# Layer-1 weight cast schedule, half-slot casts, placement of the conv staging buffer, and lead of the next tile's input preparation in the output-projection loops

A Trainium2 kernel in raw Bass for eight cores, reviewed for correctness before it was run.

## The reference

~~~python
import jax, jax.numpy as jnp
from jax import lax
import numpy as np
D_MODEL = 2048
BATCH = 16
SEQ = 2048
DEPTH = 2
WIDTH_POOL = D_MODEL // 4
WIDTH_CONV = (3 * D_MODEL) // 8
WIDTH_SGU = D_MODEL - WIDTH_POOL - WIDTH_CONV
POOL_WINDOWS = (2, 4, 8, 16)
N_POOL_GROUPS = len(POOL_WINDOWS)
POOL_GROUP_DIM = WIDTH_POOL // N_POOL_GROUPS
CONV_WIDTH = 31
N_SGU_HEADS = 6
SGU_HEAD_DIM = WIDTH_SGU // N_SGU_HEADS
CHUNK = 128
D_FF = 4 * D_MODEL
IN_WIDTH = WIDTH_POOL + 2 * WIDTH_CONV + 2 * WIDTH_SGU
N_MOD = 6
LN_EPS = 1e-5
ALPHA = (2.0 * DEPTH) ** 0.25
BETA = (8.0 * DEPTH) ** -0.25
MOD_INIT = 0.5
kernel_name = 'hybrid_pool_conv_sgu_deepnorm_block'
def _layer_norm(x, g, b):
    xf = x.astype(jnp.float32)
    mu = jnp.mean(xf, axis=-1, keepdims=True)
    var = jnp.mean(jnp.square(xf - mu), axis=-1, keepdims=True)
    y = (xf - mu) * lax.rsqrt(var + LN_EPS)
    return (y * g.astype(jnp.float32) + b.astype(jnp.float32)).astype(x.dtype)
def _causal_mean_minus_self(a, window):
    S = a.shape[1]
    af = a.astype(jnp.float32)
    cs = jnp.cumsum(af, axis=1)
    lagged = jnp.pad(cs, ((0, 0), (window, 0), (0, 0)))[:, :S]
    count = jnp.minimum(jnp.arange(1, S + 1, dtype=jnp.float32), float(window))
    mean = (cs - lagged) / count[None, :, None]
    return (mean - af).astype(a.dtype)
def _pool_mixer(a, w_grp, ls):
    B, S, _ = a.shape
    a = a.reshape(B, S, N_POOL_GROUPS, POOL_GROUP_DIM)
    pooled = jnp.stack([_causal_mean_minus_self(a[:, :, g], w) for g, w in enumerate(POOL_WINDOWS)], axis=2)
    y = jnp.einsum('bsgc,gcd->bsgd', pooled, w_grp)
    return y.reshape(B, S, WIDTH_POOL) * ls
def _conv_module(val, gate, conv_w, conv_b, ln_g, ln_b):
    h = val * jax.nn.sigmoid(gate)
    h = lax.conv_general_dilated(
        h, conv_w[:, None, :].astype(h.dtype), window_strides=(1,),
        padding=[(CONV_WIDTH - 1, 0)],
        dimension_numbers=('NWC', 'WIO', 'NWC'),
        feature_group_count=WIDTH_CONV) + conv_b
    h = _layer_norm(h, ln_g, ln_b)
    return jax.nn.silu(h)
def _sgu(z, w_s, b_s, ln_g, ln_b):
    z = jax.nn.gelu(z, approximate=False)
    u, v = jnp.split(z, 2, axis=-1)
    v = _layer_norm(v, ln_g, ln_b)
    B, S, _ = v.shape
    n_chunks = S // CHUNK
    v = v.reshape(B, n_chunks, CHUNK, N_SGU_HEADS, SGU_HEAD_DIM)
    mask = jnp.tril(jnp.ones((CHUNK, CHUNK), dtype=w_s.dtype))
    v = jnp.einsum('hts,bnshd->bnthd', w_s * mask, v) + b_s.T[:, :, None]
    return u * v.reshape(B, S, WIDTH_SGU)
def setup_inputs(seed: int = 0) -> dict:
    key = jax.random.key(seed)
    ks = jax.random.split(key, 24)
    f32 = jnp.float32
    nrm = lambda k, shape, s: jax.random.normal(k, shape, f32) * s
    L, D = DEPTH, D_MODEL
    return {
        'x': nrm(ks[0], (BATCH, SEQ, D), 1.0),
        'c': nrm(ks[1], (BATCH, D), 1.0),
        'w_mod': nrm(ks[2], (L, D, N_MOD * D), MOD_INIT * D ** -0.5),
        'b_mod': nrm(ks[3], (L, N_MOD * D), 0.02),
        'w_in': nrm(ks[4], (L, D, IN_WIDTH), D ** -0.5),
        'w_pool': nrm(ks[5], (L, N_POOL_GROUPS, POOL_GROUP_DIM, POOL_GROUP_DIM), POOL_GROUP_DIM ** -0.5),
        'ls_pool': 1.0 + nrm(ks[6], (L, WIDTH_POOL), 0.02),
        'conv_w': nrm(ks[7], (L, CONV_WIDTH, WIDTH_CONV), CONV_WIDTH ** -0.5),
        'conv_b': nrm(ks[8], (L, WIDTH_CONV), 0.02),
        'ln_conv_g': 1.0 + nrm(ks[9], (L, WIDTH_CONV), 0.02),
        'ln_conv_b': nrm(ks[10], (L, WIDTH_CONV), 0.02),
        'w_sgu': nrm(ks[11], (L, N_SGU_HEADS, CHUNK, CHUNK), CHUNK ** -0.5),
        'b_sgu': 1.0 + nrm(ks[12], (L, N_SGU_HEADS, CHUNK), 0.02),
        'ln_sgu_g': 1.0 + nrm(ks[13], (L, WIDTH_SGU), 0.02),
        'ln_sgu_b': nrm(ks[14], (L, WIDTH_SGU), 0.02),
        'w_out': nrm(ks[15], (L, D, D), BETA * D ** -0.5),
        'ln_mix_g': 1.0 + nrm(ks[16], (L, D), 0.02),
        'ln_mix_b': nrm(ks[17], (L, D), 0.02),
        'w_ff1': nrm(ks[18], (L, D, D_FF), D ** -0.5),
        'w_ff2': nrm(ks[19], (L, D_FF, D), BETA * D_FF ** -0.5),
        'ln_ff_g': 1.0 + nrm(ks[20], (L, D), 0.02),
        'ln_ff_b': nrm(ks[21], (L, D), 0.02),
    }
def reference(x, c, w_mod, b_mod, w_in, w_pool, ls_pool, conv_w, conv_b, ln_conv_g, ln_conv_b,
              w_sgu, b_sgu, ln_sgu_g, ln_sgu_b, w_out, ln_mix_g, ln_mix_b,
              w_ff1, w_ff2, ln_ff_g, ln_ff_b):
    c_act = jax.nn.silu(c)
    split_at = [WIDTH_POOL, WIDTH_POOL + WIDTH_CONV, WIDTH_POOL + 2 * WIDTH_CONV]
    for l in range(DEPTH):
        mod = c_act @ w_mod[l] + b_mod[l]
        sh_m, sc_m, g_m, sh_f, sc_f, g_f = [m[:, None, :] for m in jnp.split(mod, N_MOD, axis=-1)]
        h = x * (1.0 + sc_m) + sh_m
        p = h @ w_in[l]
        a, val, gate, z = jnp.split(p, split_at, axis=-1)
        y_pool = _pool_mixer(a, w_pool[l], ls_pool[l])
        y_conv = _conv_module(val, gate, conv_w[l], conv_b[l], ln_conv_g[l], ln_conv_b[l])
        y_sgu = _sgu(z, w_sgu[l], b_sgu[l], ln_sgu_g[l], ln_sgu_b[l])
        y = jnp.concatenate([y_pool, y_conv, y_sgu], axis=-1) @ w_out[l]
        x = _layer_norm(ALPHA * x + g_m * y, ln_mix_g[l], ln_mix_b[l])
        h = x * (1.0 + sc_f) + sh_f
        f = jnp.square(jax.nn.relu(h @ w_ff1[l])) @ w_ff2[l]
        x = _layer_norm(ALPHA * x + g_f * f, ln_ff_g[l], ln_ff_b[l])
    return x
~~~

## The kernel before

This version passed the check below.

Parts that the change does not touch are left out, as marked.

~~~python
import numpy as np
import concourse.bass as bass
import concourse.mybir as mybir
from concourse.bass_utils import run_bass_kernel_spmd
from contextlib import ExitStack
F32 = mybir.dt.float32
BF16 = mybir.dt.bfloat16
U8 = mybir.dt.uint8
I32 = mybir.dt.int32
F32R = mybir.dt.float32r
AF = mybir.ActivationFunctionType
ALU = mybir.AluOpType
D = 2048
KC = 16
T = 512
L_ALL = 2
SEQ = 2048
NSLOT = 44
SLOTE = 8192
ALPHA = (2.0 * L_ALL) ** 0.25
EPS = 1e-5
EPSM = EPS / (ALPHA * ALPHA)
NCORES = 8
NGC = 192
NTILE = 8
NR = 6
PHASES = [("M", 0), ("F", 0), ("M", 1), ("F", 1)]
# ... lines 28 to 50 left out
class K:
    def __init__(self, nc, es):
        self.nc, self.es = nc, es
        self.eng = {}
        for name, h in (("pe", nc.tensor), ("act", nc.scalar), ("dve", nc.vector),
                        ("pool", nc.gpsimd), ("sp", nc.sync)):
            self.eng[name] = Eng(h, self.newsem("e_" + name), is_pe=(name == "pe"))
    def newsem(self, name):
        return Sem(self.es.enter_context(self.nc.semaphore(name)))
    def _waits(self, E, reads, writes):
        deps = {}
        def add(tk):
            s, v = tk
            if deps.get(s, 0) < v:
                deps[s] = v
        for R in reads:
            for O in R.overlaps():
                if O.w is not None:
                    add(O.w)
        for R in writes:
            for O in R.overlaps():
                if O.w is not None:
                    add(O.w)
                for tk in O.r.items():
                    add(tk)
        for s, v in deps.items():
            if s is E.sem and E.is_pe:
                continue
            if E.known.get(s, 0) >= v:
                continue
            E.h.wait_ge(s.h, v)
            E.known[s] = v
    def op(self, eng, fn, reads=(), writes=(), inc=True):
        E = self.eng[eng]
# ... lines 85 to 90 left out
        for R in reads:
            if R.r.get(E.sem, 0) < v:
                R.r[E.sem] = v
        for R in writes:
# ... lines 95 to 97 left out
    def dma(self, q, out, in_, reads, writes, sem, **kw):
        E = self.eng[q]
# ... lines 100 to 109 left out
    def dmas(self, q, pairs, reads, writes, sem):
        E = self.eng[q]
# ... lines 112 to 117 left out
        for R in writes:
            R.w = (sem, sem.count)
            R.r = {}
class Buf:
    def __init__(self, arena_ap, lo, nbytes, name):
        self.a, self.lo, self.nbytes, self.name = arena_ap, lo, nbytes, name
        self.reg = Region("sb", lo, lo + nbytes, name)
        self._subs = {}
    def v(self, dt, lo=0, n=None):
        esz = 4 if dt in (F32, I32, F32R) else (2 if dt == BF16 else 1)
        if n is None:
            n = (self.nbytes - lo) // esz
        return self.a[:, self.lo + lo:self.lo + lo + n * esz].bitcast(dt)
    def sub(self, lo, nbytes):
        key = (lo, nbytes)
        if key not in self._subs:
            self._subs[key] = Region("sb", self.lo + lo, self.lo + lo + nbytes, f"{self.name}[{lo}]")
        return self._subs[key]
NMS = 12
SLOT_COLS = [8192, 8192, 8192, 6144, 6144, 8192, 8192, 4096] + [8192] * 36
MOD_AFTER = {"M": [0, 2, 5, 6], "F": [15, 18, 21, 24]}
def _mod_plan():
    plan = {("M", 0, 0): [8, 9, 10, 11]}
    for t in range(6):
        plan[("M", 0, 1 + t)] = [12 + 2 * t, 13 + 2 * t]
    for t in range(6):
        plan[("F", 0, 2 + t)] = [24 + 4 * t + i for i in range(4)]
    return plan
def _cast_plan():
    plan, keep = {}, {}
    f0 = [NMS + s for s in range(32)]
    pre = f0[3::8]
    for i, g in enumerate(pre):
        plan[("M", 0, 2 + i)] = [g]
    for i, g in enumerate(g for g in f0 if g not in pre):
        keep[g] = (0, 1, 1, 2, 2, 3, 3)[i % 7]
    l1 = [NSLOT + s for s in range(NSLOT)]
    for ph, l, ti, n in [("F", 0, 3, 2)] + [("F", 0, t, 6) for t in range(4, 8)] + [("M", 1, t, 2) for t in range(8)]:
        plan[(ph, l, ti)], l1 = l1[:n], l1[n:]
    for g in list(range(NMS)) + l1:
        keep[g] = 0
    return plan, keep
def build_program():
    nc = bass.Bass("TRN2", target_bir_lowering=False)
    ntok = NTILE * T
    def dram(name, shape, dt, kind):
        return nc.dram_tensor(name, shape, dt, kind=kind).ap()
    x_d = dram("x", [ntok, D], F32, "ExternalInput")
    y_d = dram("y", [ntok, D], F32, "ExternalOutput")
    wsl_d = dram("wsl", [L_ALL * NSLOT * 128, SLOTE], F32, "ExternalInput")
    wmod_d = dram("wmod", [NGC // 4 * 128, 8192], F32, "ExternalInput")
    bmod_d = dram("bmod", [128, NGC], F32, "ExternalInput")
    c2_d = dram("c2", [128, 32], F32, "ExternalInput")
    NPP = L_ALL * (24 * 8 + 6 * 3 + 4 + 16 * 4 + 12)
    pp_d = dram("pp", [128, NPP], F32, "ExternalInput")
    bsr_d = dram("bsr", [L_ALL, 6 * 128], F32, "ExternalInput")
    wp_d = dram("wp", [128, L_ALL * 4 * 128], F32, "ExternalInput")
    wst_d = dram("wst", [128, L_ALL * 6 * 128], F32, "ExternalInput")
    wb_d = dram("wb", [L_ALL * NSLOT * 128, SLOTE], BF16, "Internal")
    HW = 32 + SEQ
    hb_d = dram("hb", [L_ALL * 2 * 6 * 128, HW], BF16, "Internal")
    xs_d = [None] + [dram(f"xs{i}", [NTILE * 128, KC * T], F32, "Internal") for i in range(1, 4)]
    Region._all = {}
    es = ExitStack()
    with es:
        k = K(nc, es)
        ARENA = 212800
        arena_t = es.enter_context(nc.sbuf_tensor("arena", [128, ARENA], U8))
        arena = arena_t[:, :]
        psum_t = es.enter_context(nc.psum_tensor("ps", [128, 8 * 512], F32))
        psum = psum_t[:, :]
# ... lines 189 to 191 left out
        def nextbank():
            i = rr[0] % 6
            rr[0] += 1
            return banks[i], bank_r[i]
        SUMB, SQB = 6, 7
        cur = [0]
        def alloc(name, nbytes):
            lo = (cur[0] + 63) // 64 * 64
            cur[0] = lo + nbytes
            assert cur[0] <= ARENA, (name, cur[0])
            return Buf(arena, lo, nbytes, name)
        HT = alloc("hT", 16384)
        PRE = alloc("pre", 32768)
        U0 = (cur[0] + 63) // 64 * 64
        cur[0] = U0 + 65536
        WR = [alloc(f"wr{i}", 8192) for i in range(NR)]
        uo = [U0]
        def ualloc(name, nbytes):
            lo = (uo[0] + 63) // 64 * 64
            uo[0] = lo + nbytes
            assert uo[0] <= U0 + 65536, (name, uo[0] - U0)
            return Buf(arena, lo, nbytes, name)
        YT = ualloc("yT", 16384)
        AT = ualloc("aT", 2 * 528 * 4)
        PT = ualloc("ptmp", 2 * 528 * 4)
        NR4 = 6
        R4 = Buf(arena, PRE.lo, NR4 * 4352, "r4")
        HC = Buf(arena, PT.lo, 3 * 1024, "hcT")
        VLN = Buf(arena, AT.lo, 4 * 768 * 2, "vln")
        assert PT.lo + PT.nbytes - AT.lo >= 4 * 768 * 2
        VG = Buf(arena, PRE.lo + 6 * 2048, 4 * 768 * 4, "vg")
        XT = [ualloc(f"xt{i}", 2048) for i in range(7)]
        XB = ualloc("xb", 4 * 2048)
        CW = ualloc("cw", 24 * 8 * 32 * 2)
        WMT = ualloc("wmt", 6 * 128 * 2)
        WPB = ualloc("wpb", 4 * 128 * 2)
        B2 = ualloc("b2", 6 * 128 * 4)
        WST32 = Buf(arena, XB.lo, 3072, "wst32")
        BSR = Buf(arena, XB.lo + 3072, 3072, "bsr")
        WP32 = Buf(arena, XB.lo + 6144, 2048, "wp32")
        H1 = Buf(arena, U0, 65536, "h1T")
        WMB = [Buf(arena, PRE.lo, 16384, "wmb0"), Buf(arena, PRE.lo + 16384, 16384, "wmb1"), HT]
        XN = WR[0:4]
        XI = alloc("xi", 4 * 2048)
        XR = alloc("xr", 4 * 2048)
        XO = alloc("xo", 2 * 2048)
        ACC = alloc("acc", 2 * 2048)
        ONE32 = alloc("one32", 512)
        TMPA = alloc("tmpa", 2048)
        FT = alloc("ft", 2 * 2048)
        XT += [alloc(f"xt{i}", 2048) for i in range(7, 10)]
        SQT = FT
        ID32 = alloc("id32", 512)
        I4 = alloc("i4", 128)
        ONEB = alloc("oneb", 256)
        PP = alloc("pp", NPP * 4)
        MOD2 = alloc("mod2", NGC * 2 * 4)
        DER = alloc("der", 4 * L_ALL * 32 * 4)
        INVC = alloc("invc", 4 * 16 * 4)
        AHALO = alloc("ahalo", 4 * 16 * 4)
        SMALL = alloc("small", 512)
        EPSB = alloc("eps", 16)
        BMD = alloc("bmd", NGC * 4)
        CSTAT = alloc("cstat", KC * 32 * 2)
        C2 = Buf(arena, FT.lo, 128, "c2")
        ONESF = ONE32
        IOTA = Buf(arena, FT.lo + 1024, 64, "iota")
        IOTF = Buf(arena, FT.lo + 1088, 64, "iotf")
        XT += [Buf(arena, b.lo + i * 2048, 2048, f"xt{b.name}{i}") for b in (XR, XO) for i in range(b.nbytes // 2048)]
        assert len(XT) == KC
        ppo = {}
        o = 0
        for nm, n in (("convw", 24 * 8), ("convb", 6), ("lncg", 6), ("lncb", 6), ("ls", 4),
                      ("lnmg", 16), ("lnmb", 16), ("lnfg", 16), ("lnfb", 16), ("sgg", 6), ("sgb", 6)):
            ppo[nm] = (o, n)
            o += L_ALL * n
        assert o == NPP
        def ppv(nm, l, i0=0, n=1):
            o, per = ppo[nm]
# ... lines 271 to 284 left out
        r4sem = [k.newsem(f"r4_{i}") for i in range(NR4)]
        R_slot = {(g, h): Region("d_wb", 2 * g + h, 2 * g + h + 1, f"wb{g}_{h}")
                  for g in range(L_ALL * NSLOT) for h in range(2)}
        R_xs = {(i, t, kc): Region(f"d_xs{i}", t * 16 + kc, t * 16 + kc + 1, f"xs{i}_{t}_{kc}")
                for i in range(4) for t in range(NTILE) for kc in range(KC)}
        R_y = {(t, kc): Region("d_y", t * 16 + kc, t * 16 + kc + 1, f"y_{t}_{kc}")
               for t in range(NTILE) for kc in range(KC)}
        R_hb = {(l, ti, c): Region("d_hb", (l * NTILE + ti) * 6 + c, (l * NTILE + ti) * 6 + c + 1, f"hb{l}_{ti}_{c}")
                for l in range(L_ALL) for ti in range(NTILE) for c in range(6)}
        items = [(ph, l, ti) for ph, l in PHASES for ti in range(NTILE)]
        mod_plan = _mod_plan()
        cast_plan, keep_at = _cast_plan()
        pre = PRE.v(F32).rearrange("p (k t) -> p k t", t=T)
        hT = HT.v(BF16).rearrange("p (k t) -> p k t", t=T)
        yT = YT.v(BF16).rearrange("p (k t) -> p k t", t=T)
        h1T = H1.v(BF16).rearrange("p (k t) -> p k t", t=T)
        aT = AT.v(F32).rearrange("p (g t) -> p g t", t=528)
        hcT = HC.v(BF16).rearrange("p (c t) -> p c t", t=T)
        vln = VLN.v(BF16).rearrange("p (b f) -> p b f", f=768)
        vg = VG.v(F32).rearrange("p (i f) -> p i f", f=768)
        ptmp = PT.v(F32).rearrange("p (i t) -> p i t", t=528)
        xi = XI.v(F32).rearrange("p (i t) -> p i t", t=T)
        xr_ = XR.v(F32).rearrange("p (i t) -> p i t", t=T)
# ... lines 308 to 334 left out
        def hcr(c):
            return HC.sub(c % 3 * 1024, 1024)
        def atr(s):
            return AT.sub(s * 2112, 2112)
# ... lines 339 to 350 left out
        for buf, src in ((C2, c2_d), (BMD, bmod_d), (PP, pp_d)):
            k.dma("sp", buf.v(F32), src, [], [buf.reg], csem[(PP, C2, BMD).index(buf)])
        k.op("dve", lambda: nc.vector.memset(EPSB.v(F32)[:, 0:1], EPS), [], [EPSB.reg])
        k.op("dve", lambda: nc.vector.memset(EPSB.v(F32)[:, 1:2], EPSM), [EPSB.reg], [EPSB.reg])
# ... lines 355 to 374 left out
        def mod_group(grp, *wbufs):
            n = KC // len(wbufs)
            bank, bankr = nextbank()
            for kc in range(KC):
                j, wbuf = kc % 4, wbufs[kc // n]
                wv = wbuf.v(BF16)[:, kc % n * 512:(kc % n + 1) * 512]
                k.op("pe", lambda kc=kc, j=j, bank=bank, wv=wv: nc.tensor.matmul(
                    bank[32 * j:32 * j + 32, :], lhsT=cstat[:, kc, :], rhs=wv,
                    start=(kc < 4), stop=(kc >= KC - 4)), [wbuf.reg, CSTAT.reg], [bankr], inc=(kc % n == n - 1))
            k.op("act", lambda bank=bank: nc.scalar.activation(out=modt, in_=bank, func=AF.Copy), [bankr], [MODT])
            modq.append(grp)
        def mod_fold():
            if not modq:
                return
            grp = modq.pop(0)
            bank, bankr = nextbank()
            for c4 in range(4):
                k.op("pe", lambda c4=c4, bank=bank: nc.tensor.matmul(
                    bank[:, c4 * 2:c4 * 2 + 2], lhsT=modt[:, c4 * 128:(c4 + 1) * 128], rhs=selb,
                    start=True, stop=True), [MODT, I4.reg], [bankr], inc=(c4 == 3))
            gc = grp * 4
            k.op("dve", lambda bank=bank, gc=gc: nc.vector.tensor_tensor(
                out=mod2[:, gc * 2:gc * 2 + 8].rearrange("p (c b) -> p c b", b=2),
                in0=bank[:, 0:8].rearrange("p (c b) -> p c b", b=2),
                in1=BMD.v(F32)[:, gc:gc + 4].unsqueeze(2).to_broadcast([128, 4, 2]), op=ALU.add),
                [bankr, BMD.reg], [MOD2.sub(gc * 8, 32)])
            l, m, q = grp // 24, (grp % 24) // 4, grp % 4
            if q == 3 and m in (1, 4):
                idx = S1M if m == 1 else S1F
                k.op("dve", lambda: nc.vector.tensor_scalar(out=dv(idx, l), in0=mod_all(l, m), scalar1=1.0,
                                                           scalar2=None, op0=ALU.add), [modr(l, m)], [dr(idx, l)])
            if q == 3 and m in (2, 5):
                idx = GMA if m == 2 else GFA
                k.op("dve", lambda: nc.vector.tensor_scalar(out=dv(idx, l), in0=mod_all(l, m), scalar1=1.0 / ALPHA,
                                                           scalar2=None, op0=ALU.mult), [modr(l, m)], [dr(idx, l)])
        stream = []
        for it in items:
            ph, l, ti = it
            mods = dict(zip(MOD_AFTER[ph], mod_plan.get(it, [])))
            for s in (0, 1, 2, 5, 3, 4, 6, 7, 8, 9, 10, 11) if ph == "M" else range(12, 44):
                stream += [("w", l, s, h, ti) for h in range(1 if s == 7 else 2)]
                if s in mods:
                    stream += [("mod", mods[s], h) for h in range(2)]
        st = {"issued": 0, "taken": 0}
        def half(s, h):
            n = 4096 if s == 7 else SLOT_COLS[s] // 2
            return slice(h * n, (h + 1) * n), n
        def w_issue():
            i = st["issued"]
            key = stream[i]
            rb_ = WR[i % NR]
            if key[0] == "mod":
                _, g, h = key
                k.dma("pool", rb_.v(BF16), wmod_d[g * 128:(g + 1) * 128, h * 4096:(h + 1) * 4096], [], [rb_.reg],
                      ringsem_sw[i % NR], max_dma_last_dim=8192)
            else:
                _, l, s, h, ti = key
                g = l * NSLOT + s
                cols, n = half(s, h)
                rows = slice(g * 128, (g + 1) * 128)
                if ti <= keep_at.get(g, -1):
                    k.dma("pool", rb_.v(BF16)[:, 0:n], wsl_d[rows, cols], [], [rb_.reg], ringsem_sw[i % NR],
                          max_dma_last_dim=8192)
                else:
                    assert R_slot[g, h].w is not None
                    k.dma("sp", rb_.v(BF16)[:, 0:n], wb_d[rows, cols], [R_slot[g, h]], [rb_.reg], ringsem[i % NR])
            st["issued"] += 1
        def w_get(*key, hold=0):
            i = st["taken"]
            assert stream[i][:len(key)] == key, (stream[i], key)
            while st["issued"] <= min(i + NR - 1 - hold, len(stream) - 1):
                w_issue()
            st["taken"] += 1
            if key[0] == "w":
                _, l, s, h, ti = stream[i]
                g = l * NSLOT + s
                if keep_at.get(g, -1) == ti:
                    cols, n = half(s, h)
                    k.dma("sp", wb_d[g * 128:(g + 1) * 128, cols], WR[i % NR].v(BF16)[:, 0:n], [WR[i % NR].reg],
                          [R_slot[g, h]], stsem[i % NR])
            return WR[i % NR]
        def mod_here(it, s):
            mods = dict(zip(MOD_AFTER[it[0]], mod_plan.get(it, [])))
            if s in mods:
                mod_fold()
                a = w_get("mod", mods[s], 0)
                mod_group(mods[s], a, w_get("mod", mods[s], 1, hold=1))
        casts = {"n": 0, "queue": [], "credit": 0.0, "rate": 0.0}
        def cast_tile(it, ticks):
            while casts["queue"]:
                cast_one()
            casts["queue"] = list(cast_plan.get(it, []))
            casts["credit"], casts["rate"] = 0.0, len(casts["queue"]) / (0.9 * ticks)
        def cast_one():
            g = casts["queue"].pop(0)
            s = castsem[casts["n"] % 8]
            casts["n"] += 1
            n = SLOT_COLS[g % NSLOT]
            rows = slice(g * 128, (g + 1) * 128)
            E = k.eng["pool"]
            if E.known.get(s, 0) < s.count:
                E.h.wait_ge(s.h, s.count)
                E.known[s] = s.count
            k.dma("pool", wb_d[rows, 0:n], wsl_d[rows, 0:n], [], [R_slot[g, 0], R_slot[g, 1]], s, max_dma_last_dim=8192)
        later = []
        def step(n=1):
            for _ in range(n):
                if later:
                    later.pop(0)()
        def tick(n=1):
            casts["credit"] += casts["rate"] * n
            while casts["queue"] and casts["credit"] >= 1.0:
                casts["credit"] -= 1.0
                cast_one()
        def ln_stats(nfeat, eps_col):
            inv = 1.0 / nfeat
            k.op("act", lambda: nc.scalar.activation(out=tmpa, in_=banks[SUMB], func=AF.Square, scale=inv),
                 [bank_r[SUMB]], [TMPA.reg])
            k.op("dve", lambda: nc.vector.scalar_tensor_tensor(out=tmpa, in0=banks[SQB], scalar=inv, in1=tmpa,
                                                              op0=ALU.mult, op1=ALU.subtract),
                 [bank_r[SQB], TMPA.reg], [TMPA.reg])
            k.op("act", lambda: nc.scalar.activation(out=tmpa, in_=tmpa, func=AF.Sqrt,
                                                    bias=epsb[:, eps_col:eps_col + 1], scale=1.0),
                 [TMPA.reg, EPSB.reg], [TMPA.reg])
            k.op("dve", lambda: nc.vector.reciprocal(out=banks[SQB], in_=tmpa), [TMPA.reg], [bank_r[SQB]])
        xocnt = [0]
        def main_ln(it):
            ph, l, ti = it
            gname, bname = ("lnmg", "lnmb") if ph == "M" else ("lnfg", "lnfb")
            pi = PHASES.index((ph, l))
            lastp = pi == len(PHASES) - 1
            def norm(kc):
# ... lines 507 to 514 left out
            def store(q):
                k.dma("act", xs_d[pi + 1][ti * 128:(ti + 1) * 128, q * 2048:(q + 1) * 2048],
                      PRE.v(F32)[:, q * 2048:(q + 1) * 2048], [prr(q * 4 + j) for j in range(4)],
                      [R_xs[pi + 1, ti, q * 4 + j] for j in range(4)], presem[q])
            def put(kc):
# ... lines 520 to 526 left out
                k.op("act", lambda: nc.scalar.activation(out=xo[:, s, :], in_=bank, func=AF.Copy), [bankr], [xor_(s)])
                k.dma("sp", y_d[ti * T:(ti + 1) * T, kc * 128:(kc + 1) * 128].rearrange("(b p) f -> p b f", p=128),
                      xo[:, s, :].rearrange("p (b f) -> p b f", f=128), [xor_(s)], [R_y[ti, kc]], xosem[s])
            def one(kc):
                norm(kc)
                if lastp and kc >= 2:
                    put(kc - 2)
                if not lastp and kc % 4 == 1 and kc > 1:
                    store(kc // 4 - 1)
            out = [lambda: ln_stats(float(D), 1)]
            out += [lambda kc=kc: one(kc) for kc in range(KC)]
            if lastp:
                out += [lambda: put(KC - 2), lambda: put(KC - 1)]
            else:
                out += [lambda: store(3)]
            return out
        def resid_evac(it, gidx, oc, bank, bankr):
            ph, l, ti = it
            b = ti * T // SEQ
            s = oc % 4
            res, resr = (XT[oc].v(F32), XT[oc].reg) if it[:2] == PHASES[0] else (xr_[:, s, :], xrr(s))
            k.op("dve", lambda: nc.vector.scalar_tensor_tensor(
                out=pre[:, oc, :], in0=bank, scalar=dsc(gidx, l, oc, b), in1=res,
                op0=ALU.mult, op1=ALU.add), [bankr, resr, dr(gidx, l)], [prr(oc)])
            sqd, sqr = (acc[:, 1, :], accr[1]) if oc == 0 else (ft[:, oc % 2, :], ftr(oc % 2))
            k.op("act", lambda: nc.scalar.activation(out=sqd, in_=pre[:, oc, :], func=AF.Square), [prr(oc)], [sqr])
            if oc == 1:
                k.op("pool", lambda: nc.gpsimd.tensor_tensor(out=acc[:, 0, :], in0=pre[:, 0, :], in1=pre[:, 1, :],
                                                            op=ALU.add), [prr(0), prr(1)], [accr[0]])
            if oc > 1:
                k.op("pool", lambda: nc.gpsimd.tensor_tensor(out=acc[:, 0, :], in0=acc[:, 0, :], in1=pre[:, oc, :],
                                                            op=ALU.add), [accr[0], prr(oc)], [accr[0]])
            if oc > 0:
                k.op("pool", lambda: nc.gpsimd.tensor_tensor(out=acc[:, 1, :], in0=acc[:, 1, :], in1=sqd,
                                                            op=ALU.add), [accr[1], sqr], [accr[1]])
        def stats():
            for i, bn in enumerate((SUMB, SQB)):
                k.op("pe", lambda i=i, bn=bn: nc.tensor.matmul(
                    banks[bn], lhsT=ONE32.v(F32), rhs=acc[:, i, :], start=True, stop=True),
                    [ONE32.reg, accr[i]], [bank_r[bn]])
        def resid_load(it, oc):
            ph, l, ti = it
            pi = PHASES.index((ph, l))
            if pi == 0:
                return
            s = oc % 4
            k.dma("sp", xr_[:, s, :], xs_d[pi][ti * 128:(ti + 1) * 128, oc * T:(oc + 1) * T],
                  [R_xs[pi, ti, oc]], [xrr(s)], xrsem[s])
        def h_load(it, kc):
            ph, l, ti = it
            pi = PHASES.index((ph, l))
            s = kc % 4
            if pi == 0:
                if s == 0:
                    q = kc // 4
                    buf = (XI, XB)[q % 2]
                    k.dma("sp", buf.v(F32).rearrange("p (b f) -> p b f", f=512),
                          x_d[ti * T:(ti + 1) * T, q * 512:(q + 1) * 512].rearrange("(b p) f -> p b f", p=128),
                          [], [buf.reg], xisem[q % 2])
            else:
                k.dma("sp", xi[:, s, :], xs_d[pi][ti * 128:(ti + 1) * 128, kc * T:(kc + 1) * T],
                      [R_xs[pi, ti, kc]], [xir(s)], xisem[s])
        def h_first(it):
            ahead = 8 if it[:2] == PHASES[0] else 4
            for kc in range(ahead):
                h_load(it, kc)
        def h_next(it, kc):
            if it[:2] != PHASES[0]:
                ahead = kc + 4
            else:
                ahead = kc + 5 if kc % 4 == 3 else KC
            if ahead < KC:
                h_load(it, ahead)
        def turn(kc):
            buf = (XI, XB)[kc // 4 % 2]
            bank, bankr = nextbank()
            for tb in range(4):
# ... lines 604 to 607 left out
            return bank, bankr
        def h_make(it, kc):
            ph, l, ti = it
            pi = PHASES.index((ph, l))
            b = ti * T // SEQ
            s = kc % 4
            sidx, shm = (S1M, 0) if ph == "M" else (S1F, 3)
            if pi == 0:
                bank, bankr = turn(kc)
                src, srcr = XT[kc].v(F32), XT[kc].reg
                k.op("dve", lambda: nc.vector.tensor_copy(out=src, in_=bank), [bankr], [srcr])
            else:
                src, srcr = xi[:, s, :], xir(s)
            k.op("act", lambda: nc.scalar.activation(
                out=hT[:, kc, :], in_=src, func=AF.Identity, scale=dsc(sidx, l, kc, b), bias=shv(l, shm, kc, b)),
                [srcr, dr(sidx, l), modr(l, shm)], [hr(kc)])
        k.op("pool", lambda: nc.gpsimd.memset(ONESF.v(F32), 1.0), [], [ONESF.reg])
        k.op("pool", lambda: nc.gpsimd.affine_select(
            out=ID32.v(F32), in_=ONESF.v(F32), pattern=[[1, 128]], compare_op=ALU.is_equal,
# ... lines 627 to 717 left out
        def mixer(it, nxt):
# ... lines 719 to 722 left out
            sums = (sums0 if l == 0 else mixer_consts(l)) if ti == 0 else None
            def keep(c):
                r0, t0 = ((l * 2 + b) * 6 + c) * 128, 32 + (ti * T) % SEQ
                k.dma("sp", hb_d[r0:r0 + 128, t0:t0 + T], hcT[:, c % 3, :], [hcr(c)], [R_hb[l, ti, c]], hbsem[c % 3])
# ... lines 727 to 739 left out
            SPREAD_AT = {5: 0, 7: 1, 8: 2, 9: 3, 11: 4}
# ... lines 741 to 817 left out
            for g in range(4):
# ... lines 819 to 821 left out
                if seq_start:
                    k.op("pool", lambda: nc.gpsimd.memset(aT[:, s, 0:16], 0.0), [], [atr(s)])
                else:
                    k.op("pool", lambda: nc.gpsimd.tensor_copy(out=aT[:, s, 0:16], in_=ahalo[:, g]),
                         [AHALO.sub(g * 64, 64)], [atr(s)])
                bank, bankr = nextbank()
# ... lines 828 to 837 left out
            for c in range(6):
# ... lines 839 to 860 left out
                if len(cpend) > 1:
                    cpend.pop(0)()
                tick(2)
            mod_fold()
# ... lines 865 to 877 left out
            SMR = [SMALL.sub(0, 384)]
            for tb in range(4):
                for half in range(2):
                    bank, bankr = nextbank()
                    for kc in range(KC):
                        wbuf = wz[half * 2 + kc // 8]
                        wv = wbuf.v(BF16)[:, kc % 8 * 384:(kc % 8 + 1) * 384]
                        k.op("pe", lambda kc=kc, wv=wv, bank=bank, tb=tb: nc.tensor.matmul(
                            bank[:, 0:384], lhsT=hT[:, kc, tb * 128:(tb + 1) * 128],
                            rhs=wv, start=(kc == 0), stop=(kc == KC - 1)),
                            [wbuf.reg, hr(kc)], [bankr], inc=(kc % 8 == 7))
                    if tb == 0 and half == 0:
                        cnorm.pop(0)()
                        cnorm.pop(0)()
                    k.op("act", lambda half=half, bank=bank: nc.scalar.activation(
                        out=vg[:, tb, half * 384:(half + 1) * 384], in_=bank[:, 0:384], func=AF.Gelu),
                        [bankr], [vgr(tb)])
                    if (tb, half) != (0, 0) and cnorm:
                        cnorm.pop(0)()
                sm = small[:, tb * 16:tb * 16 + 16]
                k.op("dve", lambda: nc.vector.bn_stats(out=sm[:, 0:6], in_=vg[:, tb, 0:384]), [vgr(tb)], SMR)
# ... lines 899 to 913 left out
            for h in range(6):
                if h % 2 == 0:
                    wbuf = w_get("w", l, 6 + h // 4, h // 2 % 2)
                bank, bankr = nextbank()
                mm16(bank, bankr, wbuf, h, hT, hr)
                k.op("act", lambda: nc.scalar.activation(out=yT[:, 10 + h, :], in_=bank, func=AF.Gelu),
                     [bankr], [yr(10 + h)])
                if h == 2:
                    if nxt:
                        h_first(nxt)
                    for oc in range(4):
                        resid_load(it, oc)
                for g in ((), (), (0,), (1, 2), (3,), (4,))[h]:
                    sgu(g)
                tick()
                if h == 3:
                    mod_here(it, 6)
            sgu(5)
            mod_fold()
            korder = [4, 5, 6, 7, 8, 9, 0, 1, 2, 3, 10, 11, 12, 13, 14, 15]
            for oc in range(KC):
                if oc % 2 == 0:
                    wbuf = w_get("w", l, 8 + oc // 4, oc // 2 % 2)
                bank, bankr = nextbank()
                mm16(bank, bankr, wbuf, oc, yT, yr, order=korder)
                resid_evac(it, GMA, oc, bank, bankr)
                if oc + 4 < KC:
                    resid_load(it, oc + 4)
                if nxt:
                    h_make(nxt, oc)
                    h_next(nxt, oc)
                tick()
            later.append(stats)
            later.extend(main_ln(it))
        def ffn(it, nxt):
            ph, l, ti = it
            cast_tile(it, 128)
            for j in range(64):
                if j % 2 == 0:
                    wbuf = w_get("w", l, 12 + j // 4, j // 2 % 2)
                bank, bankr = nextbank()
                mm16(bank, bankr, wbuf, j, hT, hr)
                fr = ftr(j % 2)
                k.op("act", lambda: nc.scalar.activation(out=ft[:, j % 2, :], in_=bank, func=AF.Square), [bankr], [fr])
                k.op("dve", lambda: nc.vector.scalar_tensor_tensor(
                    out=h1T[:, j, :], in0=bank, scalar=0.0, in1=ft[:, j % 2, :], op0=ALU.is_gt, op1=ALU.mult),
                    [bankr, fr], [h1r(j)])
                if j > 0:
                    step()
                tick()
                if j % 4 == 1:
                    mod_fold()
                if j % 4 == 3:
                    mod_here(it, 12 + j // 4)
                if j == 56:
                    if nxt:
                        h_first(nxt)
                    for oc in range(4):
                        resid_load(it, oc)
            while later:
                step()
            mod_fold()
            for oc in range(KC):
                bank, bankr = nextbank()
                for h in range(2):
                    mm32(bank, bankr, w_get("w", l, 28 + oc, h), h, h1T, h1r)
                resid_evac(it, GFA, oc, bank, bankr)
                if oc + 4 < KC:
                    resid_load(it, oc + 4)
                if nxt:
                    h_make(nxt, oc)
                    h_next(nxt, oc)
                tick(4)
            later.append(stats)
            later.extend(main_ln(it))
        for n, it in enumerate(items):
            nxt = items[n + 1] if n + 1 < len(items) else None
            (mixer if it[0] == "M" else ffn)(it, nxt)
        while later:
            step()
        for s_ in xosem:
            nc.sync.wait_ge(s_.h, s_.count)
        assert st["taken"] == len(stream) == st["issued"]
    return nc
def _chunk_a(W, col):
    return W[:, col:col + 128].reshape(16, 128, 128).transpose(1, 0, 2).reshape(128, 2048)
def _slots_for_layer(w_in, w_out, w_ff1, w_ff2):
    sl = np.zeros((NSLOT, 128, SLOTE), np.float32)
    def put(s0, W, cols):
        for ci, col in enumerate(cols):
            sl[s0 + ci // 4][:, (ci % 4) * 2048:(ci % 4 + 1) * 2048] = _chunk_a(W, col)
    gv = []
    for c in range(6):
        gv += [1280 + 128 * c, 512 + 128 * c]
    put(0, w_in, gv)
    for half in range(2):
        c0 = 2816 + 384 * half
        sl[3 + half][:, :16 * 384] = w_in[:, c0:c0 + 384].reshape(16, 128, 384).transpose(1, 0, 2).reshape(128, 6144)
    put(5, w_in, [128 * g for g in range(4)] + [2048 + 128 * c for c in range(6)])
    put(8, w_out, [oc * 128 for oc in range(16)])
# ... lines 1014 to 1017 left out
def _prep_shared(inp):
    f = lambda a: np.ascontiguousarray(np.asarray(a, dtype=np.float32))
    slots = np.concatenate([_slots_for_layer(f(inp["w_in"][l]), f(inp["w_out"][l]), f(inp["w_ff1"][l]),
                                             f(inp["w_ff2"][l])) for l in range(L_ALL)], axis=0)
    slots = slots.reshape(L_ALL * NSLOT * 128, SLOTE)
    w_mod = f(inp["w_mod"])
    wmod = np.concatenate([w_mod[l].reshape(16, 128, 24, 512).transpose(2, 1, 0, 3).reshape(24 * 128, 8192)
# ... lines 1025 to 1041 left out
def _main_maps(sh, xs, batches):
    maps = []
    for r in range(len(xs)):
        c2 = np.ascontiguousarray(sh["cT"].reshape(128, 16, 16)[:, :, list(batches[r])].reshape(128, 32))
        maps.append({"x": xs[r], "wsl": sh["slots"], "wmod": sh["wmod"], "bmod": sh["bmod"], "c2": c2,
                     "pp": sh["pp"], "bsr": sh["bsr"], "wp": sh["wp"], "wst": sh["wst"]})
    return maps
def kernel(**inputs):
    x = np.asarray(inputs["x"], dtype=np.float32)
    B, S_, D_ = x.shape
# ... lines 1052 to 1054 left out
    res = run_bass_kernel_spmd(nc, _main_maps(sh, xs, [(2 * r, 2 * r + 1) for r in range(NCORES)]),
                               core_ids=list(range(NCORES)))
    out = np.stack([np.asarray(res.results[r]["y"], dtype=np.float32).reshape(2, S_, D_) for r in range(NCORES)])
    return out.reshape(B, S_, D_)
~~~

## The change

The change rebalances when layer 1's weights become bf16. Half of its FFN slots are now cast while streaming and kept on the way, the remaining slots are cast DRAM to DRAM during the layer-0 FFN, and casts are issued per half slot so that each one holds the queue for less time. The conv staging buffer `HC` moves from the pool scratch to `XB`, so pooling no longer waits for the conv history stores. In both output loops the next tile's `h_make` runs two chunks ahead of the current chunk, so that `hT` is ready when the next tile starts.

~~~diff
--- before.py
+++ after.py
@@ -150,12 +150,17 @@
     for i, g in enumerate(pre):
         plan[("M", 0, 2 + i)] = [g]
     for i, g in enumerate(g for g in f0 if g not in pre):
         keep[g] = (0, 1, 1, 2, 2, 3, 3)[i % 7]
-    l1 = [NSLOT + s for s in range(NSLOT)]
-    for ph, l, ti, n in [("F", 0, 3, 2)] + [("F", 0, t, 6) for t in range(4, 8)] + [("M", 1, t, 2) for t in range(8)]:
-        plan[(ph, l, ti)], l1 = l1[:n], l1[n:]
-    for g in list(range(NMS)) + l1:
+    l1 = [NSLOT + s for s in range(NMS)]
+    f1 = [NSLOT + NMS + s for s in range(32)]
+    for i, g in enumerate(g for j, g in enumerate(f1) if j % 2):
+        keep[g] = i % 4
+    l1 += f1[0::2]
+    for ti, n in ((3, 2), (4, 6), (5, 7), (6, 7), (7, 6)):
+        plan[("F", 0, ti)], l1 = l1[:n], l1[n:]
+    assert not l1
+    for g in range(NMS):
         keep[g] = 0
     return plan, keep
 def build_program():
     nc = bass.Bass("TRN2", target_bir_lowering=False)
@@ -215,14 +220,14 @@
         AT = ualloc("aT", 2 * 528 * 4)
         PT = ualloc("ptmp", 2 * 528 * 4)
         NR4 = 6
         R4 = Buf(arena, PRE.lo, NR4 * 4352, "r4")
-        HC = Buf(arena, PT.lo, 3 * 1024, "hcT")
         VLN = Buf(arena, AT.lo, 4 * 768 * 2, "vln")
         assert PT.lo + PT.nbytes - AT.lo >= 4 * 768 * 2
         VG = Buf(arena, PRE.lo + 6 * 2048, 4 * 768 * 4, "vg")
         XT = [ualloc(f"xt{i}", 2048) for i in range(7)]
         XB = ualloc("xb", 4 * 2048)
+        HC = Buf(arena, XB.lo, 3 * 1024, "hcT")
         CW = ualloc("cw", 24 * 8 * 32 * 2)
         WMT = ualloc("wmt", 6 * 128 * 2)
         WPB = ualloc("wpb", 4 * 128 * 2)
         B2 = ualloc("b2", 6 * 128 * 4)
@@ -416,9 +421,9 @@
                 if s in mods:
                     stream += [("mod", mods[s], h) for h in range(2)]
         st = {"issued": 0, "taken": 0}
         def half(s, h):
-            n = 4096 if s == 7 else SLOT_COLS[s] // 2
+            n = SLOT_COLS[s] // (1 if s == 7 else 2)
             return slice(h * n, (h + 1) * n), n
         def w_issue():
             i = st["issued"]
             key = stream[i]
@@ -462,21 +467,21 @@
         casts = {"n": 0, "queue": [], "credit": 0.0, "rate": 0.0}
         def cast_tile(it, ticks):
             while casts["queue"]:
                 cast_one()
-            casts["queue"] = list(cast_plan.get(it, []))
+            casts["queue"] = [(g, h) for g in cast_plan.get(it, []) for h in range(1 if g % NSLOT == 7 else 2)]
             casts["credit"], casts["rate"] = 0.0, len(casts["queue"]) / (0.9 * ticks)
         def cast_one():
-            g = casts["queue"].pop(0)
+            g, h = casts["queue"].pop(0)
             s = castsem[casts["n"] % 8]
             casts["n"] += 1
-            n = SLOT_COLS[g % NSLOT]
+            cols, n = half(g % NSLOT, h)
             rows = slice(g * 128, (g + 1) * 128)
             E = k.eng["pool"]
             if E.known.get(s, 0) < s.count:
                 E.h.wait_ge(s.h, s.count)
                 E.known[s] = s.count
-            k.dma("pool", wb_d[rows, 0:n], wsl_d[rows, 0:n], [], [R_slot[g, 0], R_slot[g, 1]], s, max_dma_last_dim=8192)
+            k.dma("pool", wb_d[rows, cols], wsl_d[rows, cols], [], [R_slot[g, h]], s, max_dma_last_dim=8192)
         later = []
         def step(n=1):
             for _ in range(n):
                 if later:
@@ -938,11 +943,11 @@
                 mm16(bank, bankr, wbuf, oc, yT, yr, order=korder)
                 resid_evac(it, GMA, oc, bank, bankr)
                 if oc + 4 < KC:
                     resid_load(it, oc + 4)
-                if nxt:
-                    h_make(nxt, oc)
-                    h_next(nxt, oc)
+                for kc in range(0 if oc == 0 else oc + 2, min(oc + 3, KC) if nxt else 0):
+                    h_make(nxt, kc)
+                    h_next(nxt, kc)
                 tick()
             later.append(stats)
             later.extend(main_ln(it))
         def ffn(it, nxt):
@@ -979,11 +984,11 @@
                     mm32(bank, bankr, w_get("w", l, 28 + oc, h), h, h1T, h1r)
                 resid_evac(it, GFA, oc, bank, bankr)
                 if oc + 4 < KC:
                     resid_load(it, oc + 4)
-                if nxt:
-                    h_make(nxt, oc)
-                    h_next(nxt, oc)
+                for kc in range(0 if oc == 0 else oc + 2, min(oc + 3, KC) if nxt else 0):
+                    h_make(nxt, kc)
+                    h_next(nxt, kc)
                 tick(4)
             later.append(stats)
             later.extend(main_ln(it))
         for n, it in enumerate(items):
~~~

## The check

The check is the build for the chip, then a run in the instruction-level simulator with its race detector on. The run must end, and the outputs must be finite and agree with the reference within bounds. The ways it can end:

A. it passes
B. a data race: two accesses to the same memory (SBUF, PSUM or DRAM) that nothing orders, a PSUM bank conflict among them
C. a semaphore race: a wait that different increments can meet, or an increment or clear that is not ordered with a wait and can change what the wait sees
D. deadlock or hang: instructions wait on each other for ever, whether the build finds the cycle, the simulator stops, or the run times out
E. NaN or inf turns up in an output or on the way
F. wrong values: finite, but they differ from the reference by more than the check allows
G. a read of memory that was never written or still holds another tile's data, or an access out of bounds
H. the build refuses the kernel: no space, an operand or instruction that the hardware rules do not allow, or a check of the builder such as low-precision accumulation
I. the chip stops the program with an error

## The review, before the run

**Cast plan counts.** `l1` holds 12 mixer slots plus `f1[0::2]`, which is 16, so 28 in all. The plan takes 2+6+7+7+6 = 28, and `assert not l1` holds. The other 16 FFN slots get `keep[g] = i % 4`. They stream through the pool queue while `ti <= keep`, are stored by `w_get` at `ti == keep`, and are read from `wb_d` afterwards. The next read of a slot comes a whole tile after its store, so `assert R_slot[g, h].w is not None` holds. The look-ahead of five entries at the end of F,0,7 reaches only the first layer-1 mixer slots, which were cast in F,0,3 and F,0,4.

**Half casts.** For slot 7, `half` gives 4096 columns at h=0, the same as before, and only h=0 is ever streamed or cast. Other slots write disjoint columns under `R_slot[g, h]`. Each `castsem` is waited to `s.count` before reuse, so no wait can be met by two different increments. The FFN supplies 64 + 16·4 = 128 ticks, so each queue empties near 90 % of its tile. Safe.

**HC on XB.** `HC` now covers the same 3072 bytes as `WST32` and the front of `XB`. In phase M,0 the input chunks in `XB` have been consumed by `turn` before the next mixer begins. The following `h_first(nxt)` comes in the `h == 2` step, after the conv part. `_waits` uses `R.overlaps()`, so the aliases are ordered. A late reader of `WST32` inside `mixer_consts` is not visible. In layer 0 the `XB` input loads already reuse those bytes, which makes such a reader unlikely.

**h_make order.** At oc=0 the loop makes kc 0, 1, 2. At oc≥1 it makes kc=oc+2, and it stops at kc=15 when oc=13. All 16 chunks are made once, and nothing runs when `nxt` is None.
- `xi` has four slots and `h_next` still follows `h_make` chunk by chunk, so the loads remain in order.
- `hT` is free, because the out loops read `yT` or `h1T`.
- PSUM banks come from `nextbank` under tracked regions, and the turns fall between complete accumulation groups.
- Every wait names an increment already emitted, so no cycle forms.

**XT, the place that deserves the least trust.** In phase M,0, `h_make(nxt, kc)` does more than fill `hT`. It runs `tensor_copy(out=src, in_=bank)` with `src = XT[kc].v(F32)`. The current tile's residual comes from the same buffer: `res, resr = (XT[oc].v(F32), XT[oc].reg) if it[:2] == PHASES[0]`. `XT` has exactly 16 entries (`assert len(XT) == KC`), one per chunk, with no second copy per tile.

The old loop called `resid_evac(it, GMA, oc, ...)` and then `h_make(nxt, oc)`, so `XT[oc]` was read just before being overwritten. The new order, traced for tile 0:
- oc=0: `resid_evac` reads `XT[0]` of tile 0, which is right. Then `h_make` writes `XT[0]`, `XT[1]` and `XT[2]` with tile 1.
- oc=1: `resid_evac` reads `XT[1]`, which now holds tile 1's x. Then `XT[3]` is overwritten.
- oc=2: it reads `XT[2]` of tile 1, and so on up to oc=15.

So 15 of 16 residual chunks come from the following 512 tokens, for tiles 0 to 6. Tile 7 escapes because its `nxt` is F,0,0, which takes `xi`. The layer norm is then taken over a wrong sum, and both layers carry it on. With x of unit variance the error is of order one.

No race is reported. Writer and reader are both DVE operations on `XT[...].reg`, and `_waits` orders them in program order, which is the wrong order. The values are finite and initialised. The later phases are safe, because their residual is loaded separately into `xr_` from `xs_d`.

**Numerics.** The kept and cast weights are the same bf16 values as before.

A 2%, B 2%, C 1%, D 1%, E 1%, F 91%, G 1%, H 1%, I 0%

Forecast: F

## The result

The version gave wrong values.

~~~text
output 0 (16, 2048, 2048): relative error 1.269e+00 (under 2e-2 is asked for); farthest at (9, 486, 1291): -4.629878520965576 for 3.223019599914551
~~~

## The repair

A later version passed the same check. Against the failing version:

~~~diff
--- before.py
+++ after.py
@@ -596,18 +596,24 @@
             for kc in range(ahead):
                 h_load(it, kc)
         def h_next(it, kc):
             if it[:2] != PHASES[0]:
                 ahead = kc + 4
             else:
                 ahead = kc + 5 if kc % 4 == 3 else KC
             if ahead < KC:
                 h_load(it, ahead)
+        def h_turns(it, oc):
+            if not it:
+                return ()
+            if it[:2] == PHASES[0]:
+                return (oc,)
+            return range(0 if oc == 0 else oc + 2, min(oc + 3, KC))
         def turn(kc):
             buf = (XI, XB)[kc // 4 % 2]
             bank, bankr = nextbank()
             for tb in range(4):
                 c0 = tb * 512 + kc % 4 * 128
                 k.op("pe", lambda tb=tb, c0=c0: nc.tensor.transpose(
                     bank[:, tb * 128:(tb + 1) * 128], buf.v(F32)[:, c0:c0 + 128], id32),
                     [buf.reg, ID32.reg], [bankr], inc=(tb == 3))
             return bank, bankr
@@ -938,19 +944,19 @@
             korder = [4, 5, 6, 7, 8, 9, 0, 1, 2, 3, 10, 11, 12, 13, 14, 15]
             for oc in range(KC):
                 if oc % 2 == 0:
                     wbuf = w_get("w", l, 8 + oc // 4, oc // 2 % 2)
                 bank, bankr = nextbank()
                 mm16(bank, bankr, wbuf, oc, yT, yr, order=korder)
                 resid_evac(it, GMA, oc, bank, bankr)
                 if oc + 4 < KC:
                     resid_load(it, oc + 4)
-                for kc in range(0 if oc == 0 else oc + 2, min(oc + 3, KC) if nxt else 0):
+                for kc in h_turns(nxt, oc):
                     h_make(nxt, kc)
                     h_next(nxt, kc)
                 tick()
             later.append(stats)
             later.extend(main_ln(it))
         def ffn(it, nxt):
             ph, l, ti = it
             cast_tile(it, 128)
             for j in range(64):
@@ -979,19 +985,19 @@
                 step()
             mod_fold()
             for oc in range(KC):
                 bank, bankr = nextbank()
                 for h in range(2):
                     mm32(bank, bankr, w_get("w", l, 28 + oc, h), h, h1T, h1r)
                 resid_evac(it, GFA, oc, bank, bankr)
                 if oc + 4 < KC:
                     resid_load(it, oc + 4)
-                for kc in range(0 if oc == 0 else oc + 2, min(oc + 3, KC) if nxt else 0):
+                for kc in h_turns(nxt, oc):
                     h_make(nxt, kc)
                     h_next(nxt, kc)
                 tick(4)
             later.append(stats)
             later.extend(main_ln(it))
         for n, it in enumerate(items):
             nxt = items[n + 1] if n + 1 < len(items) else None
             (mixer if it[0] == "M" else ffn)(it, nxt)
         while later:
~~~

## Which parts matter

Each of these was run through the same check:

- only the part of the repair at lines 605 to 605 (from `def turn(kc):`) of the failing version: gave wrong values, as before
- the repair without its part at lines 947 to 947 (from `for kc in range(0 if oc == 0 else oc + 2, min(oc + 3, KC) if nxt else `) of the failing version: gave wrong values, as before
- the repair without its part at lines 988 to 988 (from `for kc in range(0 if oc == 0 else oc + 2, min(oc + 3, KC) if nxt else `) of the failing version: passed the check

## Why

The fault is in the mixer's output loop, in the new line `for kc in range(0 if oc == 0 else oc + 2, min(oc + 3, KC) if nxt else 0):`. It runs `h_make` for the next tile up to two chunks ahead of the current chunk.

In phase M,0, `h_make` does more than fill `hT`. With `pi == 0` it sets `src, srcr = XT[kc].v(F32), XT[kc].reg` and copies the next tile's transposed input there with `nc.vector.tensor_copy(out=src, in_=bank)`. The current tile's residual is read from the same place: `resid_evac` takes `XT[oc].v(F32), XT[oc].reg` when `it[:2] == PHASES[0]`. `assert len(XT) == KC` shows one entry per chunk and no second copy for the next tile.

The order of events in one M,0 tile whose next tile is also M,0:
- At oc=0, `resid_evac` reads `XT[0]`, still the current tile. Then `h_make` writes `XT[0]`, `XT[1]` and `XT[2]` with the next tile.
- At oc=1, `resid_evac` reads `XT[1]`, already the next tile. Then `XT[3]` is written.
- At every later oc, `XT[oc]` was overwritten two trips earlier.

So 15 of the 16 residual chunks belong to the wrong tokens, for tiles 0 to 6. Tile 7 has F,0,0 as its next tile, whose `h_make` reads `xi` and does not write `XT`.

The reported worst element fits. Batch 9 is the second batch of core 4, so sequence position 486 is local token 2048 + 486 = 2534, in tile 4. Feature 1291 lies in chunk 10. That chunk is overwritten at oc=8 and read at oc=10. The location alone proves little, because the norms and matmuls spread the error over a token's features.

Nothing else objects. Writer and reader are both DVE operations tracked on `XT[...].reg`, so `_waits` orders them faithfully in the order emitted. The bytes are initialised and finite. Only the comparison with the reference can see it.

The repair adds `h_turns`, whose branch `if it[:2] == PHASES[0]: return (oc,)` puts back one chunk per trip, after `resid_evac` of the same chunk. Every `XT` entry is again read before it is overwritten. This cures the fault rather than hiding it. For all other next tiles the lead of two remains.

The runs of the parts decide which lines matter. The definition of `h_turns` alone changes nothing, since nothing calls it. Without the call in the mixer loop the values stay wrong. Without the call in the FFN loop the check passes: `items` places all M,0 tiles first, so an FFN tile never has an M,0 tile next, and there `h_turns` gives the same trips as the old range.

The cast plan, the half-slot casts, the slot 7 width in `half` and the move of `HC` to `XB` all remain in the passing version, so they are not the cause.

The evidence does not settle how the relative error of 1.269e+00 divides among tiles, because no intermediate values are printed. Keeping the lead in M,0 with extra `XT` entries would be another way; that is not run.

## On a chip

The fault would do the same harm on a chip: finished, finite and wrong outputs with no error. This rests on the code, whose waits enforce the overwrite of `XT[kc]`, for kc from 1 to 15, before the residual read, so the wrong order does not depend on timing.

## The review in hindsight

The forecast of F and its cause were right. The step that decided it was looking past `hT` at everything `h_make` writes: the review noted that `tensor_copy(out=src, in_=bank)` targets `XT[kc]`, and set that against the `res, resr` line of `resid_evac`. It then used `assert len(XT) == KC` to show there was no spare copy.

The trip-by-trip trace gave the extent, 15 of 16 chunks for tiles 0 to 6, and explained why tile 7 escapes. It also explained why the race detector would stay silent: both accesses are DVE operations ordered by `_waits`, in the wrong order.

The remark that later phases take their residual from `xr_` agrees with the runs, where the FFN part of the repair proved unnecessary. The parts it called safe, the casts and the move of `HC`, stayed unchanged in the passing version. No real flaw shows.

## What to carry to other kernels

When a producer stage is moved ahead of its consumer, list every buffer that stage writes, side copies included, and find the last read of the old contents in the new order. A lead of two chunks needs spare entries for the chunks still unread, and a buffer with exactly one entry per chunk has none. Dependency tracking that follows program order will enforce a wrong program order without complaint, so a clean race report does not clear such a change. Check each kind of neighbouring tile separately, since here the same loop line was harmful in one phase and harmless in the others.
